# A change to a kernel

A Trainium2 kernel in raw Bass. Each change is traced through the code before it is run; then its result is given, and at the end why.

## The inputs

From the reference program:

~~~python
D_MODEL = 1024
BATCH = 1
SEQ = 256
DEPTH = 2
CHUNK = 64
SB_BLOCK = 128
EPS = 1e-6
GLA_HEADS = 4
GLA_HEAD_K = 64
GLA_HEAD_V = 128
GLA_DK = GLA_HEADS * GLA_HEAD_K
GLA_DV = GLA_HEADS * GLA_HEAD_V
GLA_GATE_RANK = 16
GLA_GATE_NORMALIZER = 16.0
SB_HEADS = 8
SB_HEAD_DIM = 64
SB_D = SB_HEADS * SB_HEAD_DIM
MIX_WIDTH = GLA_DV + SB_D
IN_WIDTH = 2 * GLA_DK + 2 * GLA_DV + GLA_GATE_RANK + 3 * SB_D
CONV_WIDTH = 31
D_FF = -(-8 * D_MODEL // (3 * 256)) * 256
N_EVEN = (DEPTH + 1) // 2
N_ODD = DEPTH // 2
DEPTH_2 = 1
RET_HEADS = 4
RET_QK_DIM = 256
RET_V_DIM = 256
RET_QK = RET_HEADS * RET_QK_DIM
RET_V = RET_HEADS * RET_V_DIM
POOL_WINDOWS = (2, 4, 8, 16)
POOL_GROUPS = 4
POOL_GROUP_DIM = 256
POOL_WIDTH = POOL_GROUPS * POOL_GROUP_DIM
N_BRANCH = 2
IN_WIDTH_2 = 2 * RET_QK + 2 * RET_V + POOL_WIDTH + N_BRANCH * D_MODEL
D_FF_2 = 2816
ROPE_BASE = 10000.0
NORM_EPS = 1e-6
FFN_RES_WEIGHT = 0.5
_drawn_inputs = setup_inputs
def setup_inputs(seed=0):
    out = dict(first_inputs(seed))
    for name, value in second_inputs(seed + 1).items():
        if name != "x":
            out[name + "_2"] = value
    return out
def setup_inputs(seed=0):
    import zlib
    import numpy as np
    out = dict(_drawn_inputs(seed))
    spreads = {}
    factors = {'hy_sb_q_norm': 4.607,
     'hy_sb_k_norm': 5.044,
     'cv_b_pw1': 5.343,
     'cv_ln_b': 5.667,
     'cv_b_pw2': 3.514,
     'norm_ffn1_2': 8.0,
     'norm_mix_2': 5.706,
     'gate_bias_2': 8.0,
     'pool_scale_2': 25.351,
     'norm_ffn2_2': 29.088,
     'norm_final_2': 8.269}
    for name, (base, spread) in spreads.items():
        noise = np.random.default_rng([zlib.crc32(name.encode()), seed]).standard_normal(out[name].shape)
        drawn = base * np.exp(spread * noise) if base else spread * noise
        out[name] = __import__('jax').numpy.asarray(drawn.astype(out[name].dtype))
    for name, factor in factors.items():
        out[name] = (out[name] * factor).astype(out[name].dtype)
    return out
~~~

## The kernel

This version passes the check below. Parts that the changes do not touch are left out, as marked.

~~~python
from contextlib import ExitStack
import concourse.bass as bass
from concourse import mybir
P = 128
D = 1024
T = 256
FC = 11
UC = 2048
R = 4
S = 4
F32 = mybir.dt.float32
F32R = mybir.dt.float32r
# ... lines 13 to 34 left out
    def up(self, name, *key, by=1):
        n = self.made[name] = self.made.get(name, 0) + by
        if key:
            assert self.counting or self.value[name, key] == n
            self.value[name, key] = n
        return self.sem(name), by
    def at(self, name, *key):
        name, key = self.same.get((name, key), (name, key))
        if self.counting:
            return self.sem(name), self.value.get((name, key), 1)
        return self.sem(name), self.value[name, key]
# ... lines 46 to 49 left out
class Banks:
    def __init__(self, signals):
        self.s, self.of, self.before = signals, {}, {}
# ... lines 53 to 55 left out
    def take(self, b, *key):
        self.of[key], self.before[key] = b, self.uses[b]
        self.uses[b] += 1
        return b
    def take_turn(self, *key):
        self.turn ^= 1
        return self.take(6 + self.turn, *key)
    def room(self, *key):
        return self.s.sem(f"empty{self.of[key]}"), self.before[key]
    def full(self, *key):
        return self.s.up(f"full{self.of[key]}", *key)
    def filled(self, *key):
        return self.s.at(f"full{self.of[key]}", *key)
    def empty(self, *key):
        name = f"empty{self.of[key]}"
        self.s.value[name, key] = self.before[key] + 1
        return self.s.sem(name), 1
    def emptied(self, *key):
        return self.s.at(f"empty{self.of[key]}", *key)
class Waits:
    def __init__(self, engine):
        self.engine, self.met = engine, {}
    def wait_ge(self, sem, value):
        if self.met.get(sem.name, 0) < value:
            self.met[sem.name] = value
            self.engine.wait_ge(sem, value)
class Count:
# ... lines 83 to 85 left out
    tensor_reduce = tensor_copy = bn_stats = bn_aggr = memset = preload_act_table_set = dma_start = wait_ge = then_inc = made
def build(nc, xin, wst, wg, wg2, cst, par, brow, cosin, rmask, pmat, dft, w_dw, b_dw, out):
    NU = wst.shape[0]
    assert NU == sum(UNITS.values())
    with ExitStack() as ctx:
        def sb(name, shape, dt=F32):
            return ctx.enter_context(nc.sbuf_tensor(name, shape, dt))
        sig = Signals(nc, ctx)
        banks = Banks(sig)
        raw = sb("raw", [P, R, UC])
        whi = sb("whi", [P, S, UC], F32R)
        wlo = sb("wlo", [P, S, UC], F32R)
        xh = sb("xh", [P, 8, T], F32R)
        xl = sb("xl", [P, 8, T], F32R)
        yh = sb("yh", [P, 8, T], F32R)
        yl = sb("yl", [P, 8, T], F32R)
        h = sb("h", [P, 2, D])
        kc = sb("kc", [P, NKW])
        pr = sb("pr", [P, PARW])
        st = sb("st", [P, 96])
        sil = sb("sil", [P, 2, T])
# ... lines 107 to 112 stand in the diff
        two = sb("two", [P, 2, 256], F32R)
        rb, dgr = sts[0][:, 0, :], sts[1][:, 0, :]
        rstd, ss = st[:, 0:2], st[:, 2:4]
        junk = AR[:, 13056:14080]
        def const(name, n=P):
            return kc[:, NK[name]:NK[name] + n]
        def parm(name, k=0, n=1):
            return pr[:, PAR[name] + k:PAR[name] + k + n]
        def ar(start, *shape):
            return cut(AR, start, shape)
        def fr(start, *shape):
# ... lines 124 to 134 left out
        def tcols(t):
            return slice(P * t, P * t + P)
# ... lines 137 to 145 left out
        def hi(e, q, v):
            if v < NU:
                q.wait_ge(*sig.at("raw%d" % (v % R), v))
                if v >= S:
                    q.wait_ge(*sig.at("used", v - S))
                e.copy(whi[:, v % S, :], raw[:, v % R, :]).then_inc(*sig.up("hi", v))
        def lo(e, q, v):
            if v < NU:
                q.wait_ge(*sig.at("hi", v))
                if v >= S:
                    q.wait_ge(*sig.at("used", v - S))
                e.tensor_tensor(wlo[:, v % S, :], raw[:, v % R, :], whi[:, v % S, :].bitcast(F32),
                                ALU.subtract).then_inc(*sig.up("lo", v))
# ... lines 159 to 164 left out
        def lo_piece(e, q, v, n, k):
            s, cols = piece(v, n, k)
            q.wait_ge(*sig.at("hi_piece", v, k))
            e.tensor_tensor(wlo[:, s, cols], raw[:, s, cols], whi[:, s, cols].bitcast(F32),
                            ALU.subtract).then_inc(*sig.up("lo_piece", v, k))
            if k == n - 1:
                sig.alias("lo", (v,), "lo_piece", (v, k))
        def mm3(e, o, ah, al, bh, bl, start, stop, skip=False):
            e.matmul(o, ah, bh, start=start, stop=False, skip_group_check=skip)
            e.matmul(o, ah, bl, start=False, stop=False, skip_group_check=skip)
            return e.matmul(o, al, bh, start=False, stop=stop, skip_group_check=skip)
        def mm(e, o, a, b, start=True, stop=True, skip=False):
            return e.matmul(o, a, b, start=start, stop=stop, skip_group_check=skip)
# ... lines 178 to 185 left out
        def turn_x(e, q, name, after, t, half, src=None, to="x", ready=None):
            b = banks.take_turn(to, name, t, half)
            q.wait_ge(*banks.room(to, name, t, half))
            q.wait_ge(*(ready or h_at(after, t, half)))
            src = h[:, t, :] if src is None else src
            for i in range(4):
                k = 4 * half + i
                last = tr(e, ps[b][:, 128 * i:128 * i + 128], src[:, 128 * k:128 * k + 128])
            last.then_inc(*banks.full(to, name, t, half))
        def quarter(e, q, key, u, t, j, b, lh, ll, ready):
            if j == 0:
                banks.take(b, key, t)
                q.wait_ge(*banks.room(key, t))
            q.wait_ge(*ready(t, j))
            for k in range(4):
# ... lines 201 to 203 left out
                last = mm3(e, ps[b][:, :], lh[:, kk, tcols(t)], ll[:, kk, tcols(t)], whi[:, s, 512 * k:512 * k + 512],
                           wlo[:, s, 512 * k:512 * k + 512], kk == 0, kk == 7)
            if j == 1:
                last.then_inc(*banks.full(key, t))
                if t == 1:
                    sig.alias("used", (u + 1,), f"full{b}", (key, t))
            elif t == 1:
# ... lines 211 to 213 left out
        def chunk(e, q, key, u, ready, bank=(4, 5), lh=xh, ll=xl):
# ... lines 215 to 217 left out
        def out_part(e, q, stage, u, t, k0, lh, ll, acc, first=False, last=False):
            q.wait_ge(*lo_at(u))
            if first:
                for half in range(2):
                    banks.take(acc[half], "acc", stage, t, half)
                    q.wait_ge(*banks.room("acc", stage, t, half))
            for k in range(2):
                kk = k0 + k
                for half in range(2):
                    c = 1024 * k + 512 * half
                    end = mm3(e, ps[acc[half]][:, :], lh[:, kk, tcols(t)], ll[:, kk, tcols(t)],
                              whi[:, u % S, c:c + 512], wlo[:, u % S, c:c + 512], first and k == 0, last and k == 1)
            if last:
                end.then_inc(*banks.full("acc", stage, t, 1))
                if t == 1:
                    sig.alias("used", (u,), f"full{acc[1]}", ("acc", stage, t, 1))
            elif t == 1:
                end.then_inc(*sig.up("used", u))
        ACC = ((0, 1), (2, 3))
        def norm_act(e, q, name, after, t, x_free=None):
# ... lines 238 to 240 left out
        def norm_half_act(e, q, name, t, half, x_free=None):
# ... lines 242 to 245 left out
            for i in range(4):
                k = 4 * half + i
                last = e.activation(xh[:, k, tcols(t)], ps[b][:, 128 * i:128 * i + 128], ACT.Copy, bias=0.0,
# ... lines 249 to 257 left out
        def norm_half_dve(e, q, name, t, half):
            q.wait_ge(*sig.at("xh", name, t, half))
            b = banks.of["x", name, t, half]
            for i in range(4):
                k = 4 * half + i
                last = e.scalar_tensor_tensor(out=xl[:, k, tcols(t)], in0=ps[b][:, 128 * i:128 * i + 128],
                                              scalar=parm(name, k), in1=xh[:, k, tcols(t)].bitcast(F32), op0=ALU.mult,
                                              op1=ALU.subtract)
# ... lines 266 to 279 left out
        def residual(e, q, stage, before, t, acc, scale=None):
# ... lines 281 to 290 left out
        def split_turned_act(e, q, to, name, t, half, dh, gain=None, y_free=None):
# ... lines 292 to 295 left out
            if gain is None:
                a = e.activation(dh[:, 4 * half:4 * half + 4, tcols(t)],
                                 ps[b][:, :].rearrange("p (k c) -> p k c", k=4), ACT.Copy, bias=0.0, scale=1.0)
            else:
                for i in range(4):
                    a = e.activation(dh[:, 4 * half + i, tcols(t)], ps[b][:, 128 * i:128 * i + 128], ACT.Copy, bias=0.0,
                                     scale=gain)
            a.then_inc(*sig.up("turned_hi", to, name, t, half))
        def split_turned_dve(e, q, to, name, t, half, dh, dl, gain=None):
            q.wait_ge(*sig.at("turned_hi", to, name, t, half))
            b = banks.of[to, name, t, half]
            if gain is None:
                at = (slice(None), slice(4 * half, 4 * half + 4), tcols(t))
                d = e.tensor_tensor(dl[at], ps[b][:, :].rearrange("p (k c) -> p k c", k=4), dh[at].bitcast(F32),
                                    ALU.subtract)
            else:
                for i in range(4):
                    at = (slice(None), 4 * half + i, tcols(t))
                    d = e.scalar_tensor_tensor(out=dl[at], in0=ps[b][:, 128 * i:128 * i + 128], scalar=gain,
                                               in1=dh[at].bitcast(F32), op0=ALU.mult, op1=ALU.subtract)
# ... lines 316 to 322 left out
        def tensor_turned(e, q, f, u, j, half, b, key):
            if j == 0:
                banks.take(b, *key)
                q.wait_ge(*banks.room(*key))
            q.wait_ge(*lo_at(u))
            for m in range(2):
                for k in range(4):
                    c = 512 * k + 256 * half + P * m
                    last = mm3(e, ps[b][:, 256 * m:256 * m + 256], whi[:, u % S, c:c + P], wlo[:, u % S, c:c + P],
                               xh[:, 4 * j + k, :], xl[:, 4 * j + k, :], j == 0 and k == 0 and m == 0, j == 1 and k == 3,
                               skip=True)
            if j == 1:
                last.then_inc(*banks.full(*key))
                if half == 1:
                    sig.alias("used", (u,), f"full{b}", key)
            elif half == 1:
                last.then_inc(*sig.up("used", u))
        def tensor_ffn(e, q, f):
# ... lines 341 to 350 left out
            for j in range(1, FC):
                u = ff_in(u0, j)
                tensor_turned(e, q, f, u, 0, 0, 4, ("gate", f, j))
                if j == 1:
                    b = banks.take_turn("hid", f)
                    q.wait_ge(*banks.room("hid", f))
# ... lines 357 to 360 left out
                    last.then_inc(*banks.full("hid", f))
                tensor_turned(e, q, f, u, 0, 1, 5, ("up", f, j))
                if j == 1:
                    b = banks.take_turn("rb", f)
                    q.wait_ge(*banks.room("rb", f))
                    q.wait_ge(*sig.at("rb_diag", f))
                    mm(e, ps[b][:, 0:T], const("ones"), dgr).then_inc(*banks.full("rb", f))
                tensor_turned(e, q, f, u + 1, 1, 0, 4, ("gate", f, j))
                tensor_turned(e, q, f, u + 1, 1, 1, 5, ("up", f, j))
# ... lines 370 to 431 left out
        def vector_ffn(e, q, f):
# ... lines 433 to 442 left out
            for t in range(2):
                q.wait_ge(*sig.at("rstd", f, t))
                d = e.tensor_scalar(dgr[:, tcols(t)], ident, rstd[:, t:t + 1], 1.0, ALU.mult, ALU.mult)
            d.then_inc(*sig.up("rb_diag", f))
            for j in range(1, FC):
                u = ff_in(u0, j)
                if j == 1:
                    q.wait_ge(*sig.at("yh", f, 0))
                    e.tensor_tensor(yl[:, 0:2, :], halves(banks.of["hid", f]), yh[:, 0:2, :].bitcast(F32),
                                    ALU.subtract).then_inc(*banks.empty("hid", f))
# ... lines 453 to 459 left out
                e.tensor_tensor(hid[:, :, :], halves(5), sil[:, :, :], ALU.mult).then_inc(*banks.empty("up", f, j))
                q.wait_ge(*sig.at("yh", f, j))
                k0 = 2 * (j % 4)
                e.tensor_tensor(yl[:, k0:k0 + 2, :], hid[:, :, :], yh[:, k0:k0 + 2, :].bitcast(F32),
                                ALU.subtract).then_inc(*sig.up("yl", f, j))
# ... lines 465 to 498 left out
        wgh, wgl = two[:, 0, 0:256], two[:, 1, 0:256]
# ... lines 500 to 508 left out
        def tensor_heads(e, q, name, t):
            b = banks.take_turn("turned", name, t)
            q.wait_ge(*banks.room("turned", name, t))
# ... lines 512 to 514 left out
            last.then_inc(*banks.full("turned", name, t))
# ... lines 516 to 539 left out
        def scalar_heads_turned(e, q, name, t):
# ... lines 541 to 543 left out
            e.activation(HEADS[name][0][:, :, tcols(t)],
# ... lines 545 to 550 left out
        def tensor_gate_rank(e, q):
            b = banks.take_turn("glT")
            q.wait_ge(*banks.room("glT"))
            q.wait_ge(*sig.at("wg_lo", 0))
            q.wait_ge(*sig.at("wg_pad", 0))
            for k in range(8):
                last = mm3(e, ps[b][:, 0:256], wgh[:, 16 * k:16 * k + P], wgl[:, 16 * k:16 * k + P], xh[:, k, :],
                           xl[:, k, :], k == 0, k == 7)
            last.then_inc(*banks.full("glT"))
# ... lines 560 to 563 left out
        def tensor_gate_log(e, q):
            b = banks.take_turn("gate_log")
            q.wait_ge(*banks.room("gate_log"))
            q.wait_ge(*banks.emptied("glT"))
            q.wait_ge(*sig.at("ld_wg2", 0))
            for t in range(2):
                last = mm(e, ps[b][:, 256 * t:256 * t + 256], glT[:, tcols(t)], wg2s)
            last.then_inc(*banks.full("gate_log"))
# ... lines 572 to 589 left out
        def vector_gate_done(e, q):
            q.wait_ge(*sig.at("gate_ln", 0))
            e.scalar_tensor_tensor(out=la2, in0=la2, scalar=0.0, in1=e1, op0=ALU.min,
                                   op1=ALU.subtract).then_inc(*sig.up("log_a", 0))
        def tensor_decays(e, q):
            b = banks.take_turn("rest")
            q.wait_ge(*banks.room("rest"))
# ... lines 597 to 599 left out
            last.then_inc(*banks.full("rest"))
            b = banks.take_turn("decay")
            q.wait_ge(*banks.room("decay"))
# ... lines 603 to 606 left out
            last.then_inc(*banks.full("decay"))
# ... lines 608 to 616 left out
        def tensor_z_scores(e, q, i):
            pr0, j = 64 * (i % 2), i // 2
            kT, qT = skT[pr0:pr0 + 64, j, :], sqT[pr0:pr0 + 64, j, :]
            banks.take(0, "z", i)
            q.wait_ge(*banks.room("z", i))
# ... lines 622 to 625 left out
            mm(e, ps[0][:, 256:384], kT[:, 128:256], qT[:, 128:256]).then_inc(*banks.full("z", i))
# ... lines 627 to 638 left out
        def vector_z_scores(e, q, i):
# ... lines 640 to 642 left out
            e.scalar_tensor_tensor(out=ls, in0=z, scalar=0.0, in1=w, op0=ALU.min, op1=ALU.subtract).then_inc(*sig.up("v"))
# ... lines 644 to 646 left out
            e.tensor_tensor(kp, ls, z, ALU.subtract).then_inc(*banks.empty("z", i))
# ... lines 648 to 650 left out
        def tensor_z_between(e, q, i):
            kp, bt = zbufs[i % 2][1], ps[1]
            banks.take(1, "between", i)
            q.wait_ge(*banks.room("between", i))
            q.wait_ge(*sig.at("z_keep", i))
            mm(e, bt[:, 0:256], const("later"), kp[:, 0:256], start=True, stop=False, skip=True)
            mm(e, bt[:, 128:256], const("ones"), kp[:, 256:384], start=False, stop=False, skip=True)
            mm(e, bt[:, 256:384], const("later"), kp[:, 256:384], start=False, stop=True,
               skip=True).then_inc(*banks.full("between", i))
# ... lines 660 to 671 left out
        def tensor_z_values(e, q, i):
            w = zbufs[i % 2][2]
            bk, c0, rows = 2 + i // 4, 256 * (i // 2 % 2), slice(64 * (i % 2), 64 * (i % 2) + 64)
            if i % 4 == 0:
                banks.take(bk, "sb", i // 4)
                q.wait_ge(*banks.room("sb", i // 4))
# ... lines 678 to 681 left out
            mm(e, ps[bk][rows, c0:c0 + 256], svn[:, 0, hc], w[:, 0:256], start=True, stop=False, skip=True)
            mm(e, ps[bk][rows, c0 + 128:c0 + 256], svn[:, 1, hc], w[:, 256:384], start=False, stop=True,
               skip=True).then_inc(*(banks.full("sb", i // 4) if i % 4 == 3 else sig.up("z_read", i)))
# ... lines 685 to 688 left out
        def vector_z_values(e, q, g):
            ks = slice(4 + 2 * g, 6 + 2 * g)
            q.wait_ge(*sig.at("sb_hi", g))
            e.tensor_tensor(yl[:, ks, :], halves(2 + g), yh[:, ks, :].bitcast(F32),
                            ALU.subtract).then_inc(*banks.empty("sb", g))
        def tensor_turn_q(e, q):
            b = banks.take_turn("gqT")
            q.wait_ge(*banks.room("gqT"))
# ... lines 697 to 702 left out
            last.then_inc(*banks.full("gqT"))
# ... lines 704 to 713 left out
        def tensor_state(e, q, n):
            t, c = divmod(n, 2)
            rows = slice(64 * c, 64 * c + 64)
            b = banks.take_turn("update", n)
            q.wait_ge(*banks.room("update", n))
            q.wait_ge(*sig.at("keys", 0))
            q.wait_ge(*banks.emptied("gv", t))
            for j in range(2):
                last = mm(e, ps[b][:, 256 * j:256 * j + 256], gqn[rows, t, 256 + P * j:256 + P * j + P],
                          gvn[rows, t, 256 * j:256 * j + 256])
            last.then_inc(*banks.full("update", n))
# ... lines 725 to 746 left out
        def tensor_queried(e, q, n):
            t, c = divmod(n, 2)
            rows = slice(64 * c, 64 * c + 64)
            b = banks.take_turn("queried", n)
            q.wait_ge(*banks.room("queried", n))
            q.wait_ge(*banks.emptied("update", n))
            q.wait_ge(*banks.emptied("gqT"))
            for j in range(2):
                last = mm(e, ps[b][rows, 256 * j:256 * j + 256], gqT[:, j, 64 * n:64 * n + 64], sts[n % 2][:, j, :])
            last.then_inc(*banks.full("queried", n))
        def scalar_queried(e, q, n):
            t, c = divmod(n, 2)
            rows = slice(64 * c, 64 * c + 64)
            q.wait_ge(*banks.filled("queried", n))
            e.activation(mixn[rows, t, 0:512], ps[banks.of["queried", n]][rows, :], ACT.Copy, bias=0.0,
# ... lines 762 to 959 left out
        def vector_hybrid(e, q):
# ... lines 961 to 976 left out
            e.tensor_tensor(wgl[:, 0:128], wgr, wgh[:, 0:128].bitcast(F32), ALU.subtract).then_inc(*sig.up("wg_lo", 0))
# ... lines 978 to 1052 left out
        CH = ((0, 512), (512, 256), (768, 256))
        bp1 = ar(0, 2048)
        glu = ar(2048, 2, 512)
        spec = ar(3072, 3, 1024)
        act = ar(3072, 8, T)
        bp2 = ar(6144, 1024)
        wk, wk_raw = fr(13056, 1024), ar(3072, 1024)
        prod = ar(6144, 3, 512)
        xn = ar(6144, 2, 1024)
        ek = fr(12736, 320)
        fh, fl = (fr(8192 + 640 * n, 2, 320) for n in range(2))
# ... lines 1064 to 1069 stand in the diff
        KS = (128, 128, 65)
        def scalar_prepare(e, q, j):
            if j == 3:
                q.wait_ge(*sig.at("ld_w_dw", 0))
                e.copy(wk[0:96, :], wk_raw[0:96, :]).then_inc(*sig.up("wk_hi", 0))
                q.wait_ge(*sig.at("ld_dft", 0))
                e.copy(ek[0:96, :], e_raw[0:96, :]).then_inc(*sig.up("ek_hi", 0))
            if j == 4:
                e.copy(fh.rearrange("p t c -> p (t c)"), f_raw).then_inc(*sig.up("fh", 0))
            if j == 5:
                e.copy(gh.rearrange("p t c -> p (t c)"), g_raw).then_inc(*sig.up("gh", 0))
# ... lines 1081 to 1087 left out
        def vector_prepare(e, q, j):
            if j == 3:
                q.wait_ge(*sig.at("wk_hi", 0))
                e.tensor_tensor(wk[32:64, :], wk_raw[32:64, :], wk[32:64, :].bitcast(F32),
                                ALU.subtract).then_inc(*sig.up("wk_lo", 0))
                q.wait_ge(*sig.at("ek_hi", 0))
                e.tensor_tensor(ek[64:96, :], e_raw[64:96, :], ek[64:96, :].bitcast(F32),
                                ALU.subtract).then_inc(*sig.up("ek_lo", 0))
            if j == 4:
                q.wait_ge(*sig.at("fh", 0))
                e.tensor_tensor(fl.rearrange("p t c -> p (t c)"), f_raw, fh.rearrange("p t c -> p (t c)").bitcast(F32),
                                ALU.subtract).then_inc(*sig.up("fl", 0))
            if j == 5:
                q.wait_ge(*sig.at("gh", 0))
                e.tensor_tensor(gl.rearrange("p t c -> p (t c)"), g_raw, gh.rearrange("p t c -> p (t c)").bitcast(F32),
                                ALU.subtract).then_inc(*sig.up("gl", 0))
        def tensor_prepare(e, q, j):
            if 5 <= j < 8:
                m = j - 5
                q.wait_ge(*sig.at("wk_lo", 0))
                q.wait_ge(*sig.at("ek_lo", 0))
                for half in range(2):
                    b = banks.take_turn("spec", m, half)
                    q.wait_ge(*banks.room("spec", m, half))
# ... lines 1112 to 1127 stand in the diff
        def scalar_glu(e, q, j, t):
            q.wait_ge(*banks.emptied("pw1", j, t))
            e.activation(glu[:, t, 256:512], glu[:, t, 256:512], ACT.Sigmoid, bias=0.0,
                         scale=1.0).then_inc(*sig.up("glu_sig", j, t))
            q.wait_ge(*sig.at("glu_out", j, t))
            q.wait_ge(*sig.at("y_free", "ffn0"))
            e.copy(uh[:, t, 256 * j:256 * j + 256], glu[:, t, 0:256]).then_inc(*sig.up("u_hi", j, t))
        def freq_at(c, m):
            if c == 0:
                b, c0, group = (6, 7, 3)[m], 0, m
            else:
                b, c0, group = (None, (6, 7), (4, 5))[c][m // 2], 256 * (m % 2), m // 2
            return b, c0, group
        def tensor_forward(e, q, c):
            at, n = CH[c]
            for t in range(2):
                for j in range(at // 256, (at + n) // 256):
                    q.wait_ge(*sig.at("u_lo", j, t))
                for m in range(3):
                    b, c0, group = freq_at(c, m)
                    first = m == 0 or freq_at(c, m - 1)[2] != group
                    if t == 0 and first:
                        banks.take(b, "freq", c, group)
                        q.wait_ge(*banks.room("freq", c, group))
                        q.wait_ge(*sig.at("fl", 0))
                    f0, w = MS[m]
                    last = mm3(e, ps[b][0:w, c0:c0 + n], fh[:, t, f0:f0 + w], fl[:, t, f0:f0 + w],
                               uh[:, t, at:at + n], ul[:, t, at:at + n], t == 0 and first, t == 1, skip=True)
                    if t == 1 and (m == 2 or freq_at(c, m + 1)[2] != group):
                        last.then_inc(*banks.full("freq", c, group))
        def vector_products(e, q, c):
            at, n = CH[c]
            (bc, cc, gc), (bs, cs_, gs), (b3, c3, g3) = (freq_at(c, m) for m in range(3))
            re, other, im = (prod[:, k, 0:n] for k in (0, 1, 2))
            kr, ki, k3 = spec[:, 0, at:at + n], spec[:, 1, at:at + n], spec[0:64, 2, at:at + n]
            fr, fi = ps[bc][:, cc:cc + n], ps[bs][:, cs_:cs_ + n]
            for half in range(2):
                for t in range(2):
                    q.wait_ge(*sig.at("h_bias", t, half))
            for m in range(3):
                for half in range(2):
                    q.wait_ge(*banks.emptied("spec", m, half))
            q.wait_ge(*banks.filled("freq", c, gc))
            e.tensor_tensor(re, fr, kr, ALU.mult).then_inc(*sig.up("v"))
            q.wait_ge(*banks.filled("freq", c, gs))
            e.tensor_tensor(other, fi, ki, ALU.mult).then_inc(*sig.up("v"))
            q.wait_ge(*sig.last("v"))
            e.tensor_tensor(re, re, other, ALU.subtract).then_inc(*sig.up("real", c))
            d = e.tensor_tensor(im, fr, ki, ALU.mult)
            d.then_inc(*(sig.up("v") if gc == gs else banks.empty("freq", c, gc)))
            q.wait_ge(*sig.at("real", c))
            e.tensor_tensor(other, fi, kr, ALU.mult).then_inc(*banks.empty("freq", c, gs))
            q.wait_ge(*(sig.last("v") if gc == gs else banks.emptied("freq", c, gc)))
            q.wait_ge(*banks.emptied("freq", c, gs))
            e.tensor_tensor(im, im, other, ALU.add).then_inc(*sig.up("imag", c))
            q.wait_ge(*banks.filled("freq", c, g3))
# ... lines 1184 to 1193 stand in the diff
                q.wait_ge(*(sig.at("real", c), sig.at("imag", c), banks.emptied("freq", c, freq_at(c, 2)[2]))[m])
                if m == 2:
                    q.wait_ge(*sig.at("ld_b_dw", 0))
# ... lines 1197 to 1203 stand in the diff
            for m in range(3):
# ... lines 1205 to 1229 stand in the diff
            e.bn_aggr(mv[:, 2 * t:2 * t + 2], bn[:, t, :]).then_inc(*sig.up("v"))
            q.wait_ge(*sig.last("v"))
            e.tensor_scalar(mv[:, 2 * t + 1:2 * t + 2], mv[:, 2 * t + 1:2 * t + 2], EPS, None,
                            ALU.add).then_inc(*sig.up("ln_var", t))
# ... lines 1234 to 1254 stand in the diff
                    c = 4 * half + i
                    d = e.activation(act[:, c, tcols(t)], ps[b][:, P * i:P * i + P], ACT.Silu, scale=parm("ln_g", c),
                                     bias=parm("ln_b", c))
                    if i == 3:
                        d.then_inc(*banks.empty("normed", t, half))
                        q.wait_ge(*banks.emptied("normed", t, half))
                    elif i == 1:
                        d.then_inc(*sig.up("a"))
                        q.wait_ge(*sig.last("a"))
                    if i % 2:
                        for g in range(2):
                            q.wait_ge(*banks.filled("freq", 2, g))
                        w = (slice(None), slice(c - 1, c + 1), tcols(t))
                        e.copy(yh[w], act[w]).then_inc(*sig.up("act_hi", t, c))
        def vector_remainders(e, q, t):
            for c in range(1, 8, 2):
                w = (slice(None), slice(c - 1, c + 1), tcols(t))
                q.wait_ge(*sig.at("act_hi", t, c))
                e.tensor_tensor(yl[w], act[w], yh[w].bitcast(F32), ALU.subtract).then_inc(*sig.up("act_lo", t, c))
        def tensor_conv(e, q):
            x = x_of("mix1")
            for j in range(4):
                u = U["pw1"] + 2 * j
                for t in range(2):
                    banks.take(4 + t, "pw1", j, t)
                    for i in range(2):
                        if i == 0:
                            q.wait_ge(*banks.room("pw1", j, t))
                        q.wait_ge(*x(t, i))
                        q.wait_ge(*lo_at(u + i))
                        s = (u + i) % S
                        for k in range(4):
                            kk = 4 * i + k
                            last = mm3(e, ps[4 + t][:, :], xh[:, kk, tcols(t)], xl[:, kk, tcols(t)],
                                       whi[:, s, 512 * k:512 * k + 512], wlo[:, s, 512 * k:512 * k + 512], kk == 0, kk == 7)
                        if i == 1:
                            last.then_inc(*banks.full("pw1", j, t))
                        elif t == 1:
                            last.then_inc(*sig.up("used", u))
# ... lines 1294 to 1309 stand in the diff
            u = U["pw2"]
            q.wait_ge(*sig.at("act_lo", 0, 1))
            out_part(e, q, "cv", u, 0, 0, yh, yl, ACC[0], first=True)
            tensor_normed(e, q, 1, 0)
            tensor_normed(e, q, 1, 1)
            q.wait_ge(*sig.at("act_lo", 0, 3))
            out_part(e, q, "cv", u + 1, 0, 2, yh, yl, ACC[0])
            q.wait_ge(*sig.at("act_lo", 1, 1))
            out_part(e, q, "cv", u, 1, 0, yh, yl, ACC[1], first=True)
            q.wait_ge(*sig.at("act_lo", 1, 3))
            out_part(e, q, "cv", u + 1, 1, 2, yh, yl, ACC[1])
# ... lines 1321 to 1323 left out
            out_part(e, q, "cv", u + 3, 0, 6, yh, yl, ACC[0], last=True)
            q.wait_ge(*sig.at("act_lo", 1, 5))
            out_part(e, q, "cv", u + 2, 1, 4, yh, yl, ACC[1])
            for half in range(2):
                turn_x(e, q, "ffn1", "cv", 0, half)
            q.wait_ge(*sig.at("act_lo", 1, 7))
            out_part(e, q, "cv", u + 3, 1, 6, yh, yl, ACC[1], last=True)
            sig.alias("y_free", ("mix1",), "full3", ("acc", "cv", 1, 1))
        def scalar_conv(e, q):
            u = U["pw1"]
            norm_act(e, q, "mix1", "ffn0", 1)
# ... lines 1335 to 1346 stand in the diff
            for t in range(2):
                scalar_silu(e, q, t)
            u = U["pw2"]
            hi(e, q, u + 4)
            hi(e, q, u + 5)
            norm_act(e, q, "ffn1", "cv", 0, sig.at("x_free", "mix1"))
            hi(e, q, u + 6)
        def vector_conv(e, q):
# ... lines 1355 to 1384 stand in the diff
            lo(e, q, u + 11)
            u = U["pw2"]
            lo(e, q, u + 4)
            lo(e, q, u + 5)
            residual(e, q, "cv", "bp2", 0, ACC[0])
            norm_dve(e, q, "ffn1", 0)
            residual(e, q, "cv", "bp2", 1, ACC[1])
            lo(e, q, u + 6)
        def gpsimd_conv(e, q):
            norm_pool(e, q, "mix1", 1)
# ... lines 1395 to 1402 left out
            for t in range(2):
                q.wait_ge(*sig.at("ln_var", t))
                root(e, q, mv[:, 2 * t + 1:2 * t + 2], 1, "ln_rstd", t)
# ... lines 1406 to 1423 left out
        def tensor_pooled(e, q, g):
            b = banks.take_turn("pooled", g)
            q.wait_ge(*banks.room("pooled", g))
# ... lines 1427 to 1429 left out
            for c in (2 * g, 2 * g + 1):
                o = 256 * (c % 2)
                cols = slice(P * c, P * c + P)
                mm(e, ps[b][:, o:o + 256], vn[:, 0, cols], pm[:, g, 0:256], start=c % 2 == 0, stop=False, skip=True)
                last = mm(e, ps[b][:, o + 128:o + 256], vn[:, 1, cols], pm[:, g, 256:384], start=False, stop=True, skip=True)
            last.then_inc(*banks.full("pooled", g))
# ... lines 1436 to 1440 left out
        def vector_pooled(e, q, g):
            q.wait_ge(*sig.at("pooled_hi", g))
            e.tensor_tensor(yl[:, 2 * g:2 * g + 2, :], halves(banks.of["pooled", g]),
                            yh[:, 2 * g:2 * g + 2, :].bitcast(F32), ALU.subtract).then_inc(*banks.empty("pooled", g))
# ... lines 1445 to 1486 left out
        def vector_pool_out(e, q):
            for g in range(4):
                q.wait_ge(*sig.at("pool_hi", g))
                for k in (2 * g, 2 * g + 1):
                    d = e.scalar_tensor_tensor(out=yl[:, k, :], in0=ps[g][:, 256 * (k % 2):256 * (k % 2) + 256],
                                               scalar=parm("pool", k), in1=yh[:, k, :].bitcast(F32), op0=ALU.mult,
                                               op1=ALU.subtract)
                d.then_inc(*banks.empty("pw", g))
        def vector_rotary(e, q, key, before, t):
# ... lines 1496 to 1512 left out
            e.tensor_tensor(o[:, :, 0, :], o[:, :, 0, :], w, ALU.subtract).then_inc(*sig.up("v"))
# ... lines 1514 to 1518 left out
        def tensor_rotary_turn(e, q, key, t):
            b = banks.take_turn("rot", key, t)
            q.wait_ge(*banks.room("rot", key, t))
# ... lines 1522 to 1524 left out
            last.then_inc(*banks.full("rot", key, t))
        def scalar_rotary_turn(e, q, key, t):
# ... lines 1527 to 1529 left out
            e.activation((qT if key[0] == "q" else kT)[:, :, tcols(t)],
                         ps[banks.of["rot", key, t]][:, :].rearrange("p (k c) -> p k c", k=4), ACT.Copy, bias=0.0,
                         scale=1.0).then_inc(*banks.empty("rot", key, t))
        def tensor_ret_scores(e, q, i):
            hh, b = 2 * (i % 2), i % 2
            banks.take(b, "sc", i)
            q.wait_ge(*banks.room("sc", i))
# ... lines 1537 to 1543 left out
            last.then_inc(*banks.full("sc", i))
# ... lines 1545 to 1552 left out
        def tensor_ret_values(e, q, i):
            vc = slice(256 * i, 256 * i + 256)
            s, c0 = sc[i % 2], 256 * (i % 2)
            if i % 2 == 0:
                for t in range(2):
                    banks.take(2 + t, "pv", t, i // 2)
                    q.wait_ge(*banks.room("pv", t, i // 2))
                    q.wait_ge(*banks.emptied(f"v{i // 2}", t))
            q.wait_ge(*banks.emptied("sc", i))
            mm(e, ps[2][:, c0:c0 + 256], s[:, 0:128], vn[:, 0, vc])
            mm(e, ps[3][:, c0:c0 + 256], s[:, 128:256], vn[:, 0, vc], start=True, stop=False)
            mm(e, ps[3][:, c0:c0 + 256], s[:, 256:384], vn[:, 1, vc], start=False,
               stop=True).then_inc(*(banks.full("pv", 1, i // 2) if i % 2 else sig.up("pv", i)))
# ... lines 1566 to 1601 left out
        def tensor_ret(e, q):
# ... lines 1603 to 1625 left out
            for g in range(4):
                banks.take(g, "pw", g)
                q.wait_ge(*banks.room("pw", g))
                q.wait_ge(*banks.emptied("pooled", g))
                for dd in range(2):
                    for cc in range(2):
                        c = 512 * g + 256 * cc + P * dd
                        last = mm3(e, ps[g][:, 256 * dd:256 * dd + 256], whi[:, u % S, c:c + P], wlo[:, u % S, c:c + P],
                                   yh[:, 2 * g + cc, :], yl[:, 2 * g + cc, :], cc == 0, cc == 1)
                last.then_inc(*banks.full("pw", g))
# ... lines 1636 to 1882 left out
        def sync_program(e, q):
            def load(dst, src, name, key=0):
                e.dma_start(dst, src).then_inc(*sig.up(name, key, by=16))
# ... lines 1886 to 1990 left out
    half = 128
# ... lines 1992 to 2039 left out
def layout(i):
# ... lines 2041 to 2086 left out
    def rows(x):
        return np.broadcast_to(x.reshape(1, -1), (128, x.size))
    return {
        "x": i["x"].reshape(2, 128, 1024), "w": np.stack(seq),
        "wg": col["glr"].reshape(8, 128, 16).transpose(1, 0, 2).reshape(128, 128), "wg2": i["hy_w_gate2"][0],
        "cst": cst, "par": par, "b_gate": rows(i["hy_b_gate"][0]),
        "b_pw1": rows(i["cv_b_pw1"][0].reshape(2, 4, 256).transpose(1, 0, 2)),
        "b_pw2": rows(i["cv_b_pw2"][0]), "gate_bias": rows(i["gate_bias_2"][0]),
        "norm_final": rows(i["norm_final_2"]), "cosin": cosin, "rmask": rmask, "pmat": pmat,
# ... lines 2096 to 2114 left out
~~~

## The check

Each version is built for the chip and then run in the instruction-level simulator with its race detector on. The run must end, and the outputs must be finite and agree with the reference within bounds. A version can fail by a data race, a semaphore race, a deadlock, NaN or inf, wrong values, a read of memory that it has not written, or a refusal by the build. The simulator fills memory that was never written with NaN and refuses most reads of bytes that still belong to an earlier tile.

## Change 1, to the kernel above

~~~diff
--- before.py
+++ after.py
@@ -107,6 +107,7 @@
         hid = sb("hid", [P, 2, T])
         AR = sb("AR", [P, 14080])
         FR = nc.alloc_sbuf_tensor_at("FR", [P, 5888], F32R, offset=nc.sbuf_base - 4 * 14080 + 4 * 8192)
+        SH = nc.alloc_sbuf_tensor_at("SH", [P, 4, 256], F32R, offset=nc.sbuf_base - 4 * 14080 - 4 * 1024)
         ps = [ctx.enter_context(nc.psum_tensor(f"ps{i}", [P, 512], F32)) for i in range(8)]
         nhalf = sb("nhalf", [P, 16])
         sts = [sb(f"state{n}", [P, 2, 256]) for n in range(2)]
@@ -1064,6 +1065,7 @@
         gh, gl = (fr(9472 + 768 * n, 3, T) for n in range(2))
         f_raw, g_raw, e_raw = ar(11008, 640), ar(11648, 768), ar(12416, 320)
         sh, sl = (fr(11008 + 1536 * n, 3, 512) for n in range(2))
+        second = ((SH[:, 0, :], SH[:, 1, :]), (SH[:, 2, :], SH[:, 3, :]), (two[:, 0, :], two[:, 1, :]))
         uh, ul = (y[:, :, :].rearrange("p (t k) c -> p t (k c)", t=2) for y in (yh, yl))
         bn, mv = st[:, 32:80].rearrange("p (t c) -> p t c", t=2), st[:, 80:84]
         MS = ((0, 128), (128, 128), (256, 64))
@@ -1112,16 +1114,20 @@
                     f0, n = MS[m]
                     mm(e, ps[b][0:n, :], ek[0:96, f0:f0 + n],
                        wk[0:96, 512 * half:512 * half + 512]).then_inc(*banks.full("spec", m, half))
-        def vector_glu(e, q, j, t):
+        def vector_glu_sum(e, q, j, t):
             q.wait_ge(*banks.filled("pw1", j, t))
+            if j:
+                q.wait_ge(*sig.at("u_lo", j - 1, t))
             q.wait_ge(*sig.at("ld_bp1", 0))
             q.wait_ge(*sig.at("rstd", "mix1", t))
             e.scalar_tensor_tensor(out=glu[:, t, :], in0=ps[4 + t][:, :], scalar=rstd[:, t:t + 1],
                                    in1=bp1[:, 512 * j:512 * j + 512], op0=ALU.mult,
                                    op1=ALU.add).then_inc(*banks.empty("pw1", j, t))
+        def vector_glu_product(e, q, j, t):
             q.wait_ge(*sig.at("glu_sig", j, t))
             e.tensor_tensor(glu[:, t, 0:256], glu[:, t, 0:256], glu[:, t, 256:512],
                             ALU.mult).then_inc(*sig.up("glu_out", j, t))
+        def vector_glu_low(e, q, j, t):
             q.wait_ge(*sig.at("u_hi", j, t))
             e.tensor_tensor(ul[:, t, 256 * j:256 * j + 256], glu[:, t, 0:256],
                             uh[:, t, 256 * j:256 * j + 256].bitcast(F32), ALU.subtract).then_inc(*sig.up("u_lo", j, t))
@@ -1184,10 +1190,11 @@
             e.tensor_tensor(k3, ps[b3][0:64, c3:c3 + n], k3, ALU.mult).then_inc(*banks.empty("freq", c, g3))
         def freq_part(c, m):
             at, n = CH[c]
-            c0 = 256 if c == 2 else 0
             src = (prod[:, 0, 0:n], prod[:, 2, 0:n], spec[0:65, 2, at:at + n])[m]
             rows = slice(0, KS[m])
-            return sh[rows, m, c0:c0 + n], sl[rows, m, c0:c0 + n], src
+            if c == 1:
+                return second[m][0][rows, :], second[m][1][rows, :], src
+            return sh[rows, m, 0:n], sl[rows, m, 0:n], src
         def scalar_freq(e, q, c):
             for m in range(3):
                 hi_, _, src = freq_part(c, m)
@@ -1197,7 +1204,7 @@
                 if c == 0:
                     q.wait_ge(*sig.at("fl", 0))
                     q.wait_ge(*sig.at("gl", 0))
-                else:
+                elif c == 2:
                     q.wait_ge(*banks.filled("conv", 1, 0))
                 e.copy(hi_, src).then_inc(*sig.up("freq_hi", c, m))
         def vector_freq(e, q, c):
@@ -1205,25 +1212,24 @@
                 hi_, lo_, src = freq_part(c, m)
                 q.wait_ge(*sig.at("freq_hi", c, m))
                 e.tensor_tensor(lo_, src, hi_.bitcast(F32), ALU.subtract).then_inc(*sig.up("freq_lo", c, m))
+        def conv_bank(t, c):
+            return 6 + t if c == 2 else 2 * t + c
         def tensor_inverse(e, q, c):
             at, n = CH[c]
             for t in range(2):
-                b = 2 * t + at // 512
-                if c < 2:
-                    banks.take(b, "conv", t, at // 512)
-                    q.wait_ge(*banks.room("conv", t, at // 512))
+                b = banks.take(conv_bank(t, c), "conv", t, c)
+                q.wait_ge(*banks.room("conv", t, c))
                 for m in range(3):
                     q.wait_ge(*sig.at("freq_lo", c, m))
                     h_, l_, _ = freq_part(c, m)
                     rows = slice(0, KS[m])
-                    last = mm3(e, ps[b][:, at % 512:at % 512 + n], gh[rows, m, tcols(t)], gl[rows, m, tcols(t)], h_, l_,
-                               m == 0 and c < 2, m == 2, skip=True)
-                last.then_inc(*(sig.up("conv_part", t) if c == 1 else banks.full("conv", t, at // 512)))
+                    last = mm3(e, ps[b][:, 0:n], gh[rows, m, tcols(t)], gl[rows, m, tcols(t)], h_, l_, m == 0, m == 2)
+                last.then_inc(*banks.full("conv", t, c))
         def vector_stats(e, q, t, part):
-            b = 2 * t + part // 2
-            q.wait_ge(*(sig.at("conv_part", t) if part == 2 else banks.filled("conv", t, part // 2)))
-            e.bn_stats(bn[:, t, 6 * part:6 * part + 6], ps[b][:, 256 * (part % 2):256 * (part % 2) + 256]).then_inc(
-                *sig.up("bn", t, part))
+            c = max(0, part - 1)
+            b, c0 = conv_bank(t, c), 256 if part == 1 else 0
+            q.wait_ge(*banks.filled("conv", t, c))
+            e.bn_stats(bn[:, t, 6 * part:6 * part + 6], ps[b][:, c0:c0 + 256]).then_inc(*sig.up("bn", t, part))
         def vector_moments(e, q, t):
             for part in range(4):
                 q.wait_ge(*sig.at("bn", t, part))
@@ -1234,21 +1240,23 @@
         def vector_normed(e, q, t):
             q.wait_ge(*sig.at("ln_rstd", t))
             q.wait_ge(*sig.at("freq_lo", 2, 1))
-            for half in range(2):
-                e.tensor_scalar(xn[:, t, 512 * half:512 * half + 512], ps[2 * t + half][:, :], mv[:, 2 * t:2 * t + 1],
-                                mv[:, 2 * t + 1:2 * t + 2], ALU.subtract, ALU.mult).then_inc(*banks.empty("conv", t, half))
+            for c in range(3):
+                at, n = CH[c]
+                e.tensor_scalar(xn[:, t, at:at + n], ps[conv_bank(t, c)][:, 0:n], mv[:, 2 * t:2 * t + 1],
+                                mv[:, 2 * t + 1:2 * t + 2], ALU.subtract, ALU.mult).then_inc(*banks.empty("conv", t, c))
         def tensor_normed(e, q, t, half):
-            b = (6, 4)[t] + half
+            b = (4, 6)[t] + half
             banks.take(b, "normed", t, half)
             q.wait_ge(*banks.room("normed", t, half))
-            q.wait_ge(*banks.emptied("conv", t, half))
+            for c in ((0,), (1, 2))[half]:
+                q.wait_ge(*banks.emptied("conv", t, c))
             for i in range(4):
                 k = 4 * half + i
                 last = tr(e, ps[b][:, P * i:P * i + P], xn[:, t, P * k:P * k + P])
             last.then_inc(*banks.full("normed", t, half))
         def scalar_silu(e, q, t):
             for half in range(2):
-                b = (6, 4)[t] + half
+                b = (4, 6)[t] + half
                 q.wait_ge(*banks.filled("normed", t, half))
                 q.wait_ge(*sig.at("freq_lo", 2, 2))
                 for i in range(4):
@@ -1294,16 +1302,14 @@
                         if j == 0 and t == 0 and i == 0:
                             for half in range(2):
                                 turn_x(e, q, "mix1", "ffn0", 1, half)
-                    if j == 2 and t == 0:
-                        tensor_forward(e, q, 0)
-                    if j == 3 and t == 0:
-                        q.wait_ge(*sig.at("gl", 0))
-                        tensor_inverse(e, q, 0)
-                        tensor_forward(e, q, 1)
+                        if j >= 2 and t == 1 and i == 0:
+                            tensor_forward(e, q, j - 2)
                 sig.alias("used", (u + 1,), "full5", ("pw1", j, 1))
             sig.alias("x_free", ("mix1",), "full5", ("pw1", 3, 1))
+            q.wait_ge(*sig.at("gl", 0))
+            tensor_inverse(e, q, 0)
+            tensor_forward(e, q, 2)
             tensor_inverse(e, q, 1)
-            tensor_forward(e, q, 2)
             tensor_inverse(e, q, 2)
             tensor_normed(e, q, 0, 0)
             tensor_normed(e, q, 0, 1)
@@ -1335,12 +1341,15 @@
             hi(e, q, u + 3)
             for j in range(4):
                 scalar_glu(e, q, j, 0)
-                if j == 2:
+                hi(e, q, u + 2 * j + 4)
+                if j < 2:
+                    scalar_glu(e, q, j, 1)
+                elif j == 2:
+                    scalar_glu(e, q, 2, 1)
                     scalar_freq(e, q, 0)
-                if j == 3:
+                else:
                     scalar_freq(e, q, 1)
-                hi(e, q, u + 2 * j + 4)
-                scalar_glu(e, q, j, 1)
+                    scalar_glu(e, q, 3, 1)
                 hi(e, q, u + 2 * j + 5)
             scalar_freq(e, q, 2)
             e.preload_act_table_set("silu_and_others")
@@ -1355,30 +1364,48 @@
             u = U["pw1"]
             norm_dve(e, q, "mix1", 1)
             lo(e, q, u + 3)
-            for j in range(3):
-                vector_glu(e, q, j, 0)
-                if j == 2:
-                    vector_products(e, q, 0)
-                    vector_freq(e, q, 0)
+            for j in range(2):
+                vector_glu_sum(e, q, j, 0)
+                if j:
+                    vector_glu_low(e, q, j - 1, 1)
+                vector_glu_product(e, q, j, 0)
+                if j:
+                    lo(e, q, u + 2 * j + 3)
+                vector_glu_sum(e, q, j, 1)
+                vector_glu_low(e, q, j, 0)
+                vector_glu_product(e, q, j, 1)
                 lo(e, q, u + 2 * j + 4)
-                vector_glu(e, q, j, 1)
-                lo(e, q, u + 2 * j + 5)
-            vector_glu(e, q, 3, 0)
+            vector_glu_sum(e, q, 2, 0)
+            vector_glu_low(e, q, 1, 1)
+            vector_glu_product(e, q, 2, 0)
+            lo(e, q, u + 7)
+            vector_glu_sum(e, q, 2, 1)
+            vector_glu_low(e, q, 2, 0)
+            vector_glu_product(e, q, 2, 1)
+            vector_products(e, q, 0)
+            vector_glu_low(e, q, 2, 1)
+            vector_freq(e, q, 0)
+            vector_glu_sum(e, q, 3, 0)
+            lo(e, q, u + 8)
+            vector_glu_product(e, q, 3, 0)
+            vector_products(e, q, 1)
+            vector_glu_low(e, q, 3, 0)
+            vector_glu_sum(e, q, 3, 1)
+            vector_freq(e, q, 1)
+            vector_glu_product(e, q, 3, 1)
+            vector_glu_low(e, q, 3, 1)
             for t in range(2):
                 vector_stats(e, q, t, 0)
                 vector_stats(e, q, t, 1)
-            vector_products(e, q, 1)
-            vector_freq(e, q, 1)
-            vector_glu(e, q, 3, 1)
-            for t in range(2):
-                vector_stats(e, q, t, 2)
             vector_products(e, q, 2)
             vector_freq(e, q, 2)
             for t in range(2):
+                vector_stats(e, q, t, 2)
+            for t in range(2):
                 vector_stats(e, q, t, 3)
                 vector_moments(e, q, t)
-            vector_normed(e, q, 0)
-            vector_normed(e, q, 1)
+                vector_normed(e, q, t)
+            lo(e, q, u + 9)
             vector_remainders(e, q, 0)
             lo(e, q, u + 10)
             vector_remainders(e, q, 1)
~~~

### Trace

1. The hunks, in order.
 - Allocation: new `SH` [P,4,256] F32R at `sbuf_base - 4*14080 - 4*1024`.
 - `second`: c=1 buffers made of `SH` and `two`.
 - `vector_glu` splits into sum, product and low; the sum gains a `u_lo` wait.
 - `freq_part`: c=1 uses `second`, c=0 and c=2 use `sh`/`sl` from column 0. `scalar_freq`: the `conv` (1,0) wait is now for c=2 only.
 - `conv_bank`: banks 0,2 / 1,3 / 6,7 for c=0/1/2. `tensor_inverse`, stats, normed and silu follow it; `conv_part` goes.
 - `tensor_normed`: banks 4,5 for t=0 and 6,7 for t=1.
 - `tensor_conv`, `scalar_conv`, `vector_conv`: new orders of forward, inverse, glu, freq, `hi` and `lo`.

2. Does `SH` hit live data? The declarations run `sil` [P,2,256], `hid` [P,2,256], `AR`, each of the first two being 2048 bytes. 4*1024 bytes below `AR` is therefore exactly `sil` plus `hid`. The first write is `scalar_freq(1)`. By then Scalar has passed `sig.at("y_free", "ffn0")` in `scalar_glu`, meaning ffn0's down matmuls were done, and these needed every `yl`, the last reader of `hid`; `sil` was read before `hid`. The next owner is ffn1, whose gate results come from matmuls issued after `tensor_inverse(1)`. The Trainium skill (TensorE: Matmul & The Clock Gate) states that matmuls start and complete in program order. That closes the reuse.

3. Is `two` free? Its last visible reader is `tensor_gate_rank`, in the hybrid mixer ahead of ffn0, and the `ffn0` chain orders it. `FR` ends at `sbuf_base` exactly and `SH` does not; whether `alloc_sbuf_tensor_at` moves the base is not printed.

4. Can a new sum overwrite `glu[:, t, :]` too early? `sum(1,0)` waits `u_lo(0,0)`, which followed `u_hi(0,0)`, which followed `glu_out(0,0)`. So the product, the Scalar copy and the low subtraction are finished. Each wait must be for something already emitted on Vector: low(0,0) precedes sum(1,0); low(0,1) follows sum(1,0) but precedes sum(1,1); low(1,1) precedes sum(2,1); low(2,0) and low(2,1) precede sum(3,0) and sum(3,1). No self-wait. `product` reads the sum after `glu_sig`, itself after `emptied("pw1")`; `low` reads the product after `u_hi`. Both same-engine reads are covered.

5. Are `u_lo` counts in key order? Low goes (0,0),(0,1),(1,0),(1,1),(2,0),(2,1),(3,0),(3,1), and Scalar's glu calls have the same order. Counts agree.

6. The `lo` sequence: u+3, u+4, u+5, u+6, u+7, u+8, u+9, u+10, u+11, each once. `hi` is u+3 to u+11, each once.

7. Deadlock at the middle trip, j=2. PE at t=1, i=0 raises `used(u+4)`, then runs `tensor_forward(0)`, needing `u_lo` for j=0,1. The last, low(1,1), stands after sum(2,0), which needs `u_lo(1,0)`, emitted before it, and full pw1(2,0), already issued. PE then does i=1 and raises full(2,1). Vector's sum(2,1), low(2,0) and product(2,1) need Scalar's glu(2,0), `hi(u+8)` on `used(u+4)`, and glu(2,1). products(0) has its freq banks 6, 7, 3. low(2,1) has `u_hi(2,1)`, emitted before `scalar_freq(0)`, whose real and imag come from products(0). This closes.

8. Last trip, j=3. Scalar runs `hi(u+9)` on full(2,1), glu(3,0), `hi(u+10)` on `used(u+6)`, freq(1), glu(3,1). Vector runs sum(3,0), lo(u+8), product(3,0), products(1), low(3,0), sum(3,1), freq(1), product(3,1). PE at j=3, t=1, i=0 raises `used(u+6)`, then forward(1) waits `u_lo(2,*)`, emitted earlier, and room in 6 and 7, emptied by products(0). Vector's sum(3,1) needs `u_lo(2,1)`, emitted before it, and full(3,1), issued next. Scalar's freq(1) needs products(1), already past. No cycle. First trips are simpler: product(0,1) needs Scalar past `hi(u+4)`, hence `used(u)`, raised at j=0, t=1, i=0.

9. PE tail: inverse(0), forward(2), inverse(1), inverse(2). Forward(2) needs low(3,1), which precedes stats on Vector, and banks 4,5 emptied by sum(3,0) and sum(3,1). Inverse(1) takes bank 3 after freq(0, group 2) was emptied. Inverse(2) takes 6 and 7 after freq(1) was emptied, and needs freq_lo(2), which waits on products(2) after forward(2). Vector's stats parts 0 and 1 need only inverse(0). This closes.

10. Reuse of `sh`. c=2 writes columns 0:256 that inverse(0) read. `elif c == 2: q.wait_ge(*banks.filled("conv", 1, 0))` orders this: that increment is on inverse(0)'s last matmul, and Vector's `sl` write follows `freq_hi(2,m)`. c=1 needs no such wait because it no longer touches `sh`.

11. Reuse of `prod`. products(1) comes after vector_freq(0), which waited all `freq_hi(0,m)`, so Scalar's reads are over. Vector's own reads are ended through `glu_sig(3,0)`, which follows sum(3,0)'s completion. products(2) follows vector_freq(1) with glu waits between.

12. PSUM groups. Each conv group now owns a bank: start at m=0, stop at m=2, with 512 or 256 columns. The Trainium skill (PSUM — Partial Sum Buffer) says the start clears bits over the bank and the written quadrants; no other open group shares banks 0–3, 6 or 7 then. The pw1 group open in bank 5 during forward(0) and forward(1) is not touched, since those use 6, 7, 3 and 6, 7. Forward(2) comes after both pw1 groups close.

13. Stats and normed. Parts 0..3 map to c=0,0,1,2 with column 256 only for part 1, correct. `vector_normed` writes xn columns 0:512, 512:768, 768:1024; half 0 of `tensor_normed` waits c=0, half 1 waits c=1 and 2. xn overlaps `prod`, and `freq_lo(2,1)` covers that. Does normed(0) before stats(1,3) block? ln_rstd 0 needs only ln_var 0. Bank 7 is read by stats(1,3) and rewritten by normed(1,1) only after its room wait.

14. Normed t=0 in 4,5 waits freq(2) emptied by products(2); t=1 in 6,7 waits conv(*,2) emptied by vector_normed. `scalar_silu` uses the same `(4, 6)[t] + half`. ACC banks 0–3 wait conv c=0,1 emptied. The ffn1 turns on 6/7 wait normed(1,*) emptied by silu, which precedes everything they need.

15. `lo(u+9)` now sits after normed and before remainders(0). PE needs it at the second `out_part`, which waits `act_lo(0,3)`, so order is kept. Sync's lines are left out. If sync waits on `lo(v-4)`, u+13 is the first raw load held back by `lo(u+9)`, beyond anything needed before normed. Whether another left-out line uses `conv_part` or a `conv` key cannot be seen.

16. Weighing: no fault found. The riskiest new access is `SH` over `sil`/`hid`, closed by the `y_free` wait before it and the PE order after it; next is the c=2 reuse of `sh`, closed by `filled("conv", 1, 0)`. The remaining doubt is in left-out lines. The forecast is that the version passes.

Verdict before the run: it passes the check (chance of passing: 84 in 100).

### Result

The version passed the check. It also gave the right result on a Trainium2 chip.

## Why change 1 passed

A near version failed with a data race:

~~~text
PsumBankConflict: PSUM bank conflict (core 0): DVE READ(ps1) and the earlier PE WRITE(ps1) both use PSUM bank 1, partitions 0-31, and nothing orders them: the earlier instruction is PE instruction #2132 and engine DVE is only synchronized with PE instructions through #2120.
Prior Instruction I-2848 :  PE Matmult out=[dt.float32@ps1_set+256:[[512, 128], [1, 256]]] in=[dt.float32r@FR_49_set+2816:[[5888, 128], [1, 256]], dt.float32r@FR_49_set+2048:[[5888, 128], [1, 128]]] start_tensor_calc=False stop_tensor_calc=False tile_size=(128, 128) tile_position=(0, 0) 
[cut]
~~~

From that version to this one (the hunks that bear on the fault; one other is left out):

~~~diff
--- before.py
+++ after.py
@@ -1213,23 +1213,22 @@
                 q.wait_ge(*sig.at("freq_hi", c, m))
                 e.tensor_tensor(lo_, src, hi_.bitcast(F32), ALU.subtract).then_inc(*sig.up("freq_lo", c, m))
+        def conv_bank(t, c):
+            return 6 + t if c == 2 else 2 * t + c
         def tensor_inverse(e, q, c):
             at, n = CH[c]
             for t in range(2):
-                b = 2 * t + at // 512
-                if c < 2:
-                    banks.take(b, "conv", t, at // 512)
-                    q.wait_ge(*banks.room("conv", t, at // 512))
+                b = banks.take(conv_bank(t, c), "conv", t, c)
+                q.wait_ge(*banks.room("conv", t, c))
                 for m in range(3):
                     q.wait_ge(*sig.at("freq_lo", c, m))
                     h_, l_, _ = freq_part(c, m)
                     rows = slice(0, KS[m])
-                    last = mm3(e, ps[b][:, at % 512:at % 512 + n], gh[rows, m, tcols(t)], gl[rows, m, tcols(t)], h_, l_,
-                               m == 0 and c < 2, m == 2, skip=True)
-                last.then_inc(*(sig.up("conv_part", t) if c == 1 else banks.full("conv", t, at // 512)))
+                    last = mm3(e, ps[b][:, 0:n], gh[rows, m, tcols(t)], gl[rows, m, tcols(t)], h_, l_, m == 0, m == 2)
+                last.then_inc(*banks.full("conv", t, c))
         def vector_stats(e, q, t, part):
-            b = 2 * t + part // 2
-            q.wait_ge(*(sig.at("conv_part", t) if part == 2 else banks.filled("conv", t, part // 2)))
-            e.bn_stats(bn[:, t, 6 * part:6 * part + 6], ps[b][:, 256 * (part % 2):256 * (part % 2) + 256]).then_inc(
-                *sig.up("bn", t, part))
+            c = max(0, part - 1)
+            b, c0 = conv_bank(t, c), 256 if part == 1 else 0
+            q.wait_ge(*banks.filled("conv", t, c))
+            e.bn_stats(bn[:, t, 6 * part:6 * part + 6], ps[b][:, c0:c0 + 256]).then_inc(*sig.up("bn", t, part))
         def vector_moments(e, q, t):
             for part in range(4):
@@ -1242,12 +1241,14 @@
             q.wait_ge(*sig.at("ln_rstd", t))
             q.wait_ge(*sig.at("freq_lo", 2, 1))
-            for half in range(2):
-                e.tensor_scalar(xn[:, t, 512 * half:512 * half + 512], ps[2 * t + half][:, :], mv[:, 2 * t:2 * t + 1],
-                                mv[:, 2 * t + 1:2 * t + 2], ALU.subtract, ALU.mult).then_inc(*banks.empty("conv", t, half))
+            for c in range(3):
+                at, n = CH[c]
+                e.tensor_scalar(xn[:, t, at:at + n], ps[conv_bank(t, c)][:, 0:n], mv[:, 2 * t:2 * t + 1],
+                                mv[:, 2 * t + 1:2 * t + 2], ALU.subtract, ALU.mult).then_inc(*banks.empty("conv", t, c))
         def tensor_normed(e, q, t, half):
-            b = (6, 4)[t] + half
+            b = (4, 6)[t] + half
             banks.take(b, "normed", t, half)
             q.wait_ge(*banks.room("normed", t, half))
-            q.wait_ge(*banks.emptied("conv", t, half))
+            for c in ((0,), (1, 2))[half]:
+                q.wait_ge(*banks.emptied("conv", t, c))
             for i in range(4):
                 k = 4 * half + i
~~~

The place most easily broken is the late read `vector_stats(e, q, t, 2)`. Change 1 puts it after `vector_products(e, q, 2)` and `vector_freq(e, q, 2)`. In the kernel before, it stood ahead of both, so `tensor_inverse(e, q, 2)`, which waits `sig.at("freq_lo", c, m)`, could not start until Vector had passed that read.

The near version kept `b = 2 * t + at // 512`. For t=0 that is bank 1 for both c=1 (at 512) and c=2 (at 768). It skipped the room wait for c=2. Once `freq_lo` is up, PE writes columns 256:512 of bank 1 while Vector may read columns 0:256. The message's PE write is at `ps1_set+256` with operands `FR_49_set+2816` (`sh`, m=0) and `FR_49_set+2048` (`gl`): the third matmul of `mm3` for c=2, m=0. The DVE read is not named; it is likely stats(0,2), whose `conv_part` wait covers only c=1.

Here `return 6 + t if c == 2 else 2 * t + c` sends c=2 to banks 6 and 7, so bank 1 holds c=1 alone. It is not emptied until `vector_normed`, which follows the stats. Disjoint columns would not help: the message objects per bank, and the Trainium skill (PSUM — Partial Sum Buffer) says to guard by bank and quadrant.

The trace in hindsight. The forecast was right. Step 12 came nearest to deciding: "Each conv group now owns a bank". Step 13 mapped parts 0..3 to c=0,0,1,2 and tested stats(1,3) on bank 7. Neither asked what the later position of `vector_stats` part 2 does against inverse(2), which is the hazard the near run shows; step 16 ranked `SH` and `sh` first instead. Steps 2 and 3 rested partly on left-out ffn0 and hybrid lines, and step 15 on left-out sync lines and possible other uses of `conv_part`. The pass settles that no such line fails the check.

To carry over. When a PSUM read is moved later on its engine, find the next matmul into the same bank, other columns included, and check that its wait still comes from something after the read or that it now uses another bank.
